# A change to a kernel

A Trainium2 kernel in raw Bass. Each change is traced through the code before it is run; then its result is given, and at the end why.

## The inputs

From the reference program:

~~~python
D_MODEL = 1024
BATCH = 1
SEQ = 512
DEPTH = 2
DEC_BATCH = 1
DEC_SEQ = 64
PAST_LEN = 1024
CHUNK = 64
N_MIXERS = 2
N_A = (DEPTH + 1) // 2
N_B = DEPTH // 2
SGU_CHUNK = 128
D_SGU = 2 * D_MODEL
SGU_GROUP_DIM = 128
SGU_GROUPS = D_SGU // SGU_GROUP_DIM
N_HEADS = 16
Q_LORA = 384
KV_LORA = 256
NOPE_DIM = 64
ROPE_DIM = 32
V_DIM = 64
QK_DIM = NOPE_DIM + ROPE_DIM
ATTN_SCALE = 1.0 / math.sqrt(QK_DIM)
ROPE_BASE = 10000.0
Q_BLOCK = 128
D_FF = 4 * D_MODEL
EPS = 1e-6
NEG_INF = -1e30
kernel_name = 'streaming_sgu_mla_hybrid_step'
_drawn_inputs = setup_inputs
def setup_inputs(seed: int = 0) -> dict:
    key = jax.random.key(seed)
    ks = jax.random.split(key, 24)
    def nrm(k, shape, scale):
        return jax.random.normal(k, shape, jnp.float32) * scale
    def gain(k, shape):
        return 1.0 + 0.1 * jax.random.normal(k, shape, jnp.float32)
    return {
        'x_prompt': nrm(ks[0], (BATCH, SEQ, D_MODEL), 1.0),
        'x_sample': nrm(ks[1], (DEC_BATCH, DEC_SEQ, D_MODEL), 1.0),
        'cache_kv_latent': nrm(ks[2], (N_B, DEC_BATCH, PAST_LEN, KV_LORA), 1.0),
        'cache_k_rope': nrm(ks[3], (N_B, DEC_BATCH, PAST_LEN, ROPE_DIM), 1.0),
        'mix_norm_g': gain(ks[4], (DEPTH, D_MODEL)),
        'mlp_norm_g': gain(ks[5], (DEPTH, D_MODEL)),
        'sgu_w_in': nrm(ks[6], (N_A, D_MODEL, 2 * D_SGU), D_MODEL ** -0.5),
        'sgu_norm_g': gain(ks[7], (N_A, D_SGU)),
        'sgu_w_s': nrm(ks[8], (N_A, SGU_GROUPS, SGU_CHUNK, SGU_CHUNK), 0.5 * SGU_CHUNK ** -0.5),
        'sgu_b_s': gain(ks[9], (N_A, SGU_GROUPS, SGU_CHUNK)),
        'sgu_w_out': nrm(ks[10], (N_A, D_SGU, D_MODEL), D_SGU ** -0.5),
        'mla_w_in': nrm(ks[11], (N_B, D_MODEL, Q_LORA + KV_LORA + ROPE_DIM), D_MODEL ** -0.5),
        'mla_q_norm_g': gain(ks[12], (N_B, Q_LORA)),
        'mla_kv_norm_g': gain(ks[13], (N_B, KV_LORA)),
        'mla_w_uq': nrm(ks[14], (N_B, Q_LORA, N_HEADS * QK_DIM), Q_LORA ** -0.5),
        'mla_w_ukv': nrm(ks[15], (N_B, KV_LORA, N_HEADS * (NOPE_DIM + V_DIM)), KV_LORA ** -0.5),
        'mla_q_nope_g': gain(ks[16], (N_B, NOPE_DIM)),
        'mla_q_rope_g': gain(ks[17], (N_B, ROPE_DIM)),
        'mla_k_nope_g': gain(ks[18], (N_B, NOPE_DIM)),
        'mla_k_rope_g': gain(ks[19], (N_B, ROPE_DIM)),
        'mla_w_o': nrm(ks[20], (N_B, N_HEADS * V_DIM, D_MODEL), (N_HEADS * V_DIM) ** -0.5),
        'mlp_w_up': nrm(ks[21], (DEPTH, D_MODEL, D_FF), D_MODEL ** -0.5),
        'mlp_w_down': nrm(ks[22], (DEPTH, D_FF, D_MODEL), D_FF ** -0.5),
    }
def setup_inputs(seed=0):
    import zlib
    import numpy as np
    out = dict(_drawn_inputs(seed))
    spreads = {}
    factors = {'cache_k_rope': 3.539,
     'mla_q_norm_g': 8.0,
     'mla_q_nope_g': 8.0,
     'mla_q_rope_g': 8.0,
     'mla_k_nope_g': 8.0}
    for name, (base, spread) in spreads.items():
        noise = np.random.default_rng([zlib.crc32(name.encode()), seed]).standard_normal(out[name].shape)
        drawn = base * np.exp(spread * noise) if base else spread * noise
        out[name] = jnp.asarray(drawn.astype(out[name].dtype))
    for name, factor in factors.items():
        out[name] = (out[name] * factor).astype(out[name].dtype)
    return out
~~~

## The kernel

This version passes the check below. Parts that the changes do not touch are left out, as marked.

~~~python
from contextlib import ExitStack
import numpy as np
import concourse.bass as bass
from concourse import mybir
F32 = mybir.dt.float32
F32R = mybir.dt.float32r
ALU = mybir.AluOpType
ACT = mybir.ActivationFunctionType
AX_X = mybir.AxisListType.X
P = 128
D = 1024
KD = D // P
SEQ, DEC, PAST = 512, 64, 1024
T = SEQ + DEC
TH = T // 2
NT = 5
# ... lines 17 to 21 left out
HEADS, NOPE, ROPE, VD = 16, 64, 32, 64
QK = NOPE + ROPE
QL, KL = 384, 256
KEYS = SEQ + PAST + DEC
# ... lines 26 to 30 left out
HG = 4
# ... lines 32 to 44 left out
PAIRS = 4
# ... lines 46 to 66 left out
PIECES, PV = [], []
# ... lines 68 to 75 left out
NP, NV = len(PIECES), len(PV)
# ... lines 77 to 141 left out
def build_trunk(nc, xt, gains, stream, ws, bs, sgu_gcol, sgu_grow, cache_ct, cache_krt, lat_g, q_nope_g,
                q_rope_g, k_nope_g, rope_cs, mask_rows, out_x, out_kv, out_kr, out_v):
    with ExitStack() as ctx:
# ... lines 145 to 160 left out
        kT = place("kT", [P, HG, KEYS], F32, a_at)
# ... lines 162 to 200 left out
        sq_sum = scratch("sq_sum", [P, T])
        act_t = scratch("act_t", [P, 2, T])
# ... lines 203 to 246 left out
        ps = ctx.enter_context(nc.psum_tensor("ps", [P, 8, 512], F32))
# ... lines 248 to 258 left out
        unit_done = sem_of("unit_done")
# ... lines 260 to 271 left out
        x_sq = sem_of("x_sq")
        first_sq = sem_of("first_sq")
        first_sq_added = sem_of("first_sq_added")
        sq_added = sem_of("sq_added")
# ... lines 276 to 307 left out
        lat_turned = sem_of("lat_turned")
        lat_hi = sem_of("lat_hi")
        lat_split = sem_of("lat_split")
        kr_turned = sem_of("kr_turned")
        kr_set = sem_of("kr_set")
# ... lines 313 to 388 left out
            at = (2 if pair == 0 else 5) * 512
            return ps[:].rearrange("p b c -> p (b c)")[:, at:at + SKEYS]
# ... lines 391 to 397 stand in the diff
            if n == 0:
                return [(side[:, 0:DEC], SEQ, T)]
            if n == 1:
                return [(bank, 0, SEQ)]
            if n == 2:
                return [(side[:, 0:DEC], SEQ, T), (side[:, P:2 * P], 0, P)]
            return [(bank[:, P:SEQ], P, SEQ)]
        def latent_target(L):
            t = L % NT
# ... lines 407 to 409 left out
        def take_piece(eng, copy, p, g, piece_set):
            item, tiles = PIECES[p]
            w = len(tiles) * P
            eng.wait_ge(piece_turned, g * NP + (p + 1))
            if p >= DEEP:
                eng.wait_ge(pv_done, g * NV + (pv_of(p - DEEP) + 1))
            copy(turned[:, p % DEEP, 0:w], ps[:, PIECE_BANK + p % RING, 0:w]).then_inc(piece_set, 1)
# ... lines 417 to 422 left out
        def _(sp):
# ... lines 424 to 427 left out
            def plain(first, end, lows):
                for unit in range(first, end):
                    sp.wait_ge(split_lo, unit - first + lows + 1)
                    sp.dma_start(raw[:, unit % SLOTS, :], stream[unit]).then_inc(raw_loaded[unit % SLOTS], 16)
            def quarter(q, unit0, low0, dve_low0, last):
                for j in range(4, 12):
                    sp.wait_ge(split_lo, q * Q_LOW + (low0 - 4 + j - 3))
                    sp.dma_start(raw[:, j % SLOTS, :], stream[q * 16 + (unit0 + j)]).then_inc(raw_loaded[j % SLOTS], 16)
                for j in range(12, 16 if last else 20):
                    i = (j - 12) // 2
                    sp.wait_ge(split_lo, q * Q_LOW + (low0 + 4 + (i + 1) * len(POOL_LOW)))
                    sp.wait_ge(low_set, q * Q_DVE_LOW + (dve_low0 + (i + 1) * len(DVE_LOW)))
                    sp.dma_start(raw[:, j % SLOTS, :], stream[q * 16 + (unit0 + j)]).then_inc(raw_loaded[j % SLOTS], 16)
# ... lines 441 to 447 left out
        def _(pool):
# ... lines 449 to 460 left out
            def split(u, n, i, first=False, done_shift=0, high_shift=0):
                if not first:
# ... lines 463 to 465 left out
                    pool.wait_ge(unit_done, units)
                pool.wait_ge(raw_loaded[u], 16 if first else loads)
                nc.gpsimd.tensor_scalar(w_hi[:, u, :], raw[:, u, :], 1.0, 0.0, ALU.mult, ALU.add).then_inc(split_hi, 1)
# ... lines 469 to 473 left out
            nc.gpsimd.tensor_scalar(w_hi[:, 0, left], raw[:, 0, left], 1.0, 0.0, ALU.mult, ALU.add).then_inc(first_half, 1)
# ... lines 475 to 477 left out
            nc.gpsimd.tensor_scalar(w_hi[:, 0, right], raw[:, 0, right], 1.0, 0.0, ALU.mult, ALU.add).then_inc(split_hi, 1)
# ... lines 479 to 481 left out
            for u in range(1, SLOTS):
                split(u, u, 0, first=True)
            LATER = dict(done_shift=D_IN - U_IN, high_shift=-(U_IN - U_MLP0))
            with pool.Fori(1, U_MLP0 // SLOTS + 1, 1) as i:
                for u in range(SLOTS):
                    split(u, i * SLOTS + u, i)
            def low_unit(j, cast):
                u = j % SLOTS
# ... lines 490 to 508 stand in the diff
            def rope_products(tiles, rows):
                n = tiles.stop - tiles.start
                part = q_tok[0:rows, tiles, :, NOPE:QK]
                a, b = rope_a[0:rows, tiles], rope_b[0:rows, tiles]
                def table(which, lo, hi):
                    return cs_q[0:rows, which, tiles, lo:hi].unsqueeze(2).broadcast_to([rows, n, HG, hi - lo])
                h = ROPE // 2
                nc.gpsimd.tensor_tensor(a, part, table(0, 0, ROPE), ALU.mult).then_inc(q_step, 1)
                nc.gpsimd.tensor_tensor(b[:, :, :, 0:h], part[:, :, :, h:ROPE], table(1, 0, h),
# ... lines 518 to 520 left out
            with pool.Fori(0, NG, 1) as g:
# ... lines 522 to 529 left out
                for steps, tiles, rows in ((8, slice(0, 4), P), (11, slice(4, 5), DEC)):
                    rope_products(tiles, rows)
                    pool.wait_ge(q_step, g * 11 + steps)
                    nc.gpsimd.tensor_tensor(q_tok[0:rows, tiles, :, NOPE:QK], rope_a[0:rows, tiles],
                                            rope_b[0:rows, tiles], ALU.add).then_inc(q_ready, 1)
# ... lines 535 to 543 left out
        def _(pe):
# ... lines 545 to 549 left out
            def feature_tile(u, f, n, operand, ready, count, middle=None):
# ... lines 551 to 564 left out
                last.then_inc(unit_done, 1)
            H = (h_hi, h_lo)
            HID = (hid_hi, hid_lo)
            def norm_sums(s):
                if s == 0:
                    pe.wait_ge(first_sq_added, 2 * KD)
                else:
                    pe.wait_ge(sq_added, 9 * s + 1)
# ... lines 573 to 588 left out
            def token_chunk(chunk, parity, first_unit, width, between=None, h_count=None, tiles=None,
                            halves_apart=False, pack=False):
                for j in range(1 if h_count == 0 else 0, 4):
# ... lines 592 to 594 left out
                    for t in range(NT):
                        if j == 0:
# ... lines 597 to 600 left out
                            if tiles is not None and t in (0, 3):
                                pe.wait_ge(tile_read, tiles + (1 if t == 0 else 2))
# ... lines 603 to 634 left out
            token_chunk(0, 0, 0, 512, h_count=0,
                        between={2: lambda: norm_sums(0)})
# ... lines 637 to 669 left out
            def product(i, p, op, bank, opens, ready):
                for k in range(PAIRS):
# ... lines 672 to 674 left out
                    out, first, last = ps[:, bank, 0:TH], opens and k == 0, k == PAIRS - 1
# ... lines 676 to 680 left out
                done.then_inc(unit_done, 1)
            def mlp(f0, l0, dve_l0, b0, h_count, s, spread_n):
# ... lines 683 to 719 left out
                with pe.Fori(1, 4, 1) as q:
# ... lines 721 to 725 left out
            def turn_latents(pieces):
                for L in pieces:
                    t = L % NT
# ... lines 729 to 744 stand in the diff
                for p in pieces:
                    pe.reg_mov(filled, g * pieces_by(p) + (p // 2 + 1))
                    pe.wait_ge(ident_set, 1)
                    pe.wait_ge(piece_set(p), filled)
                if waited:
                    pe.reg_mov(freed, g * NO + waited)
                    pe.wait_ge(ident_set, 1)
                    pe.wait_ge(out_read, freed)
                elif n == 0:
                    pe.reg_mov(freed, g * KT_N + KT_N)
                    pe.wait_ge(ident_set, 1)
                    pe.wait_ge(vals_set, freed)
                for m, kt in enumerate(PIECES[pieces[0]][1]):
                    for hh in range(2):
                        h = 2 * a + hh
                        to = slice(hh * VD, hh * VD + VD)
                        if kind == "prompt":
                            bank = SAMPLE_OUT if (a, blk) == (1, 0) else PROMPT_OUT
                            at = P if (a, blk) == (1, 0) else blk * P
                            last = nc.tensor.matmul(ps[to, bank, at:at + P], vals[:, kt, h * VD:(h + 1) * VD],
                                                    turned[:, pieces[hh] % DEEP, m * P:(m + 1) * P],
                                                    start=(kt == 0), stop=(kt == blk), skip_group_check=True)
                        else:
                            w = min(P, SKEYS - kt * P)
                            last = nc.tensor.matmul(ps[to, SAMPLE_OUT, 0:DEC], vals[0:w, 4 + kt, h * VD:(h + 1) * VD],
                                                    turned[0:w, pieces[0] % DEEP, m * P + hh * DEC:m * P + hh * DEC + DEC],
                                                    start=(kt == 0), stop=(kt == 8), skip_group_check=True)
                last.then_inc(pv_done, 1)
# ... lines 773 to 781 stand in the diff
                            pe.wait_ge(piece_odd, g * (NP - EVEN_PIECES))
                        last = three(ps[0:ROWS[t], q_bank(t, first), 0:HG * QK], cqT_hi[:, k, cols(t)], cqT_lo[:, k, cols(t)],
# ... lines 784 to 794 stand in the diff
                pe.wait_ge(split_lo, g * 4 + (L_GRP + 4))
                def turn_keys(j):
                    r = key_rows(j)
# ... lines 798 to 807 left out
                for j in range(KT_N):
# ... lines 809 to 814 left out
                    elif not first:
                        pe.wait_ge(out_read, g * NO)
                    elif j == 1:
# ... lines 818 to 820 left out
                        last = three(ps[0:r, key_bank(j), :], cT_hi[:, k, keys], cT_lo[:, k, keys],
                                     w_hi[:, 3, w], w_lo[:, 3, w], k == 0, k == 1)
# ... lines 823 to 829 stand in the diff
                            out = ps[0:QK, 0, t * P:(t + 1) * P] if t < 4 else ps[0:QK, 1, 0:DEC]
                            last = nc.tensor.transpose(out, krr[0:rk, t, :], ident[0:rk, 0:rk])
                            if t >= 3:
# ... lines 833 to 839 stand in the diff
                            pe.reg_mov(freed, g * NT + (t - 1))
                        pe.wait_ge(ident_set, 1)
# ... lines 842 to 844 left out
                        for h in range(HG):
                            last = nc.tensor.transpose(ps[0:QK, t % 2, h * P:h * P + rq], q_tok[0:rq, t, h, :],
# ... lines 847 to 895 left out
                def turn(p):
                    item, tiles = PIECES[p]
# ... lines 898 to 941 left out
            def o_parts(ks, last=False):
# ... lines 943 to 947 left out
                if last:
                    done.then_inc(unit_done, 1)
# ... lines 950 to 962 left out
        def _(dve):
            def norm_stats(s):
                dve.wait_ge(stat_summed, s + 1)
                nc.vector.tensor_scalar(var_tok[:, 0:4], ps[:, STAT, 0:4], 1.0 / D, EPS, ALU.mult,
                                        ALU.add).then_inc(var_set, 1)
                nc.vector.tensor_scalar(var_tok[0:DEC, 4:5], ps[0:DEC, STAT, 4:5], 1.0 / D, EPS, ALU.mult,
                                        ALU.add).then_inc(var_set, 1)
# ... lines 970 to 978 left out
            def fold_samples(n, out, bank):
                width = out.shape[1]
                dve.wait_ge(fold_set, n + 1)
                nc.vector.tensor_tensor(out, ps[0:DEC, bank, 0:width], mixed[0:DEC, 0:width], ALU.add).then_inc(folded, 1)
            def clear_sums():
                nc.vector.memset(sq_sum[:], 0.0).then_inc(sq_added, 1)
            def low_part(m, s, nth=None):
                nth = m if nth is None else nth
                dve.wait_ge(h_hi_set, nth + (8 * s + 1))
                xm, hm, lm = x[:, ds(m, 1), :], h_hi[:, ds(m, 1), :], h_lo[:, ds(m, 1), :]
                nc.vector.scalar_tensor_tensor(out=lm, in0=xm, scalar=gains_sb[:, s, ds(m, 1)],
                                               in1=hm.bitcast(F32), op0=ALU.mult,
                                               op1=ALU.subtract).then_inc(h_ready, 1)
            def add_square(m, slot, s, nth=None):
                nth = m if nth is None else nth
                dve.wait_ge(x_sq, nth + (8 * s - 7))
                dve.wait_ge(sq_added, nth + (9 * s - 7))
# ... lines 996 to 1001 stand in the diff
            def next_operand(m, slot, s, nth=None):
                low_part(m, s, nth)
                add_square(m, slot, s, nth)
            def add_to_x(u, m, f, n):
                dve.wait_ge(unit_done, n + 1)
                dve.wait_ge(tile_read, f + 2)
                xm = x[:, ds(m, 1), :].rearrange("p o (n c) -> p (o n) c", n=2)
                nc.vector.tensor_tensor(xm, tile_psum(u % 2), xm, ALU.add).then_inc(tile_read, 1)
# ... lines 1010 to 1014 left out
            for n in range(2 * KD):
# ... lines 1016 to 1019 left out
                else:
                    dve.wait_ge(sq_added, 1)
                nc.vector.tensor_tensor(half, ps[:, 5 + n % 3, 0:TH], half, ALU.add).then_inc(first_sq_added, 1)
# ... lines 1023 to 1032 left out
            nc.vector.tensor_scalar(ss_v1[:], ss_v1[:], 1.0 / DS, EPS, ALU.mult, ALU.add).then_inc(rms_v_step, 1)
# ... lines 1034 to 1043 left out
            def gate(half):
                dve.wait_ge(half_loaded, half * 48 + 48)
                with dve.Fori(0, 2, 1) as i:
                    for u in range(4):
# ... lines 1048 to 1053 left out
                        dve.wait_ge(unit_done, f + (U_SGU + 1))
# ... lines 1055 to 1063 left out
                        nc.vector.scalar_tensor_tensor(
                            out=mixed[:, 0:SEQ].rearrange("p (c i) -> p c i", c=4),
                            in0=ps[:, b, :].rearrange("p (c i) -> p c i", c=4), scalar=sgu_g[:, ds(g, 1)],
                            in1=bias.broadcast_to([P, 4, P]), op0=ALU.mult, op1=ALU.add).then_inc(mix_read, 1)
                        nc.vector.scalar_tensor_tensor(
                            out=mixed[:, SEQ:T].unsqueeze(1), in0=ps[:, b + 1:b + 2, 0:DEC],
                            scalar=sgu_g[:, ds(g, 1)], in1=bias[:, :, 0:DEC], op0=ALU.mult,
                            op1=ALU.add).then_inc(mix_read, 1)
                        dve.wait_ge(u_set, g + 1)
                        dve.wait_ge(mix_read, g * 2 + 6)
                        nc.vector.tensor_tensor(mixed[:], mixed[:], act_t[:, slot, :], ALU.mult).then_inc(y_set, 1)
# ... lines 1075 to 1093 left out
            def mlp(f0, d0, unit0, l0, dve_l0, cast0, sum0, t0, b0, sq0, s, spread_n, last_s):
# ... lines 1095 to 1097 left out
                def add_weights(q, i, n):
# ... lines 1099 to 1103 left out
                    if n == 0:
                        dve.wait_ge(lifted, q * PAIRS + (sum0 // 4 + i + 1))
                        nc.vector.tensor_tensor(s1, s1, a22, ALU.add).then_inc(w_sum_set, 1)
# ... lines 1107 to 1120 left out
                def low_block(q, i, b):
                    dve.wait_ge(w_cast, q * Q_CAST + (cast0 + 4 + PRODUCTS * i + b + 1))
# ... lines 1123 to 1128 left out
                def up(q):
                    for j in range(8):
                        i, second = j // 2, j % 2
                        dve.wait_ge(unit_done, q * QUARTER + (d0 + j + 1))
# ... lines 1133 to 1164 left out
                def down(q, next_s=None):
                    for i in range(PAIRS):
# ... lines 1167 to 1169 left out
                        def add(p, m, cols, bank):
                            dve.wait_ge(unit_done, p0 + (p + 1))
                            dve.wait_ge(tile_read, e0 + p)
                            nc.vector.tensor_tensor(x[:, m, cols], ps[:, bank, 0:TH], x[:, m, cols],
                                                    ALU.add).then_inc(tile_read, 1)
# ... lines 1175 to 1177 left out
                        def end_sums(n):
                            if i + 1 < PAIRS:
                                add_weights(q, i + 1, n)
                        first, second = slice(0, TH), slice(TH, T)
                        if next_s is not None and i == 0:
                            clear_sums()
                        add(0, i + 4, second, Z)
                        if i == 0:
                            low_operand(q, PAIRS - 1, 2, slice(4, 7), slice(5, 8))
                        end_sums(2)
# ... lines 1188 to 1206 stand in the diff
                        dve.wait_ge(unit_done, p0 + 7)
                        dve.wait_ge(tile_read, e0 + 6)
                        nc.vector.tensor_tensor(halves(x[:, i + 4, :]),
                                                ps[:, X, 0:TH].unsqueeze(1).broadcast_to([P, 2, TH]),
                                                halves(x[:, i + 4, :]), ALU.add).then_inc(tile_read, 1)
                    if next_s is not None:
                        low_part(7, next_s, 7)
                        add_last_squares(next_s)
# ... lines 1215 to 1222 left out
            nc.vector.memset(krr[:, :, 0:NOPE], 0.0).then_inc(krr_step, 1)
            nc.vector.scalar_tensor_tensor(out=gq_col[0:NOPE, :], in0=gq_col[0:NOPE, :], scalar=SCALE,
                                           in1=gk_col[0:NOPE, :], op0=ALU.mult, op1=ALU.mult).then_inc(gq_step, 1)
            nc.vector.memset(gq_col[NOPE:QK, :], SCALE).then_inc(gq_step, 1)
# ... lines 1227 to 1238 left out
            def norm_latents(which, steps, roots, sums_wanted):
                parts = [(0, QL), (QL, KL), (QL + KL, ROPE)]
                dve.wait_ge(ss_lat_set, sums_wanted)
                for w in which:
                    nc.vector.tensor_scalar(ss_lat[:, w, :], ss_lat[:, w, :], 1.0 / parts[w][1], EPS, ALU.mult,
                                            ALU.add).then_inc(lat_step, 1)
# ... lines 1245 to 1255 left out
                                                       op1=ALU.mult).then_inc(lat_ready, 1)
            def split_latents(pieces):
                for L in pieces:
# ... lines 1259 to 1267 stand in the diff
                dve.wait_ge(lat_ready, 3 * NT)
                for tiles, r in ((slice(0, 4), P), (slice(4, 5), DEC)):
                    k_in = lat[0:r, tiles, QL + KL:QL + KL + ROPE]
                    a, b = rope_a[0:r, tiles, 0, :], rope_b[0:r, tiles, 0, :]
                    nc.vector.tensor_tensor(a, k_in, cs_sb[0:r, 0, tiles, :], ALU.mult).then_inc(krr_step, 1)
                    nc.vector.tensor_tensor(b[:, :, 0:half], k_in[:, :, half:ROPE], cs_sb[0:r, 1, tiles, 0:half],
                                            ALU.mult).then_inc(krr_step, 1)
                    nc.vector.tensor_tensor(b[:, :, half:ROPE], k_in[:, :, 0:half], cs_sb[0:r, 1, tiles, half:ROPE],
                                            ALU.mult).then_inc(krr_step, 1)
                dve.wait_ge(krr_step, 7)
# ... lines 1278 to 1283 stand in the diff
            def low_out(n, g):
                kt = g * 2 + n // 2
                dve.wait_ge(out_hi, g * NO + (n + 1))
                for src, lo, hi in out_part(n):
                    last = nc.vector.tensor_tensor(hid_lo[:, ds(kt, 1), lo:hi], src.unsqueeze(1),
# ... lines 1289 to 1291 left out
            def head_group(g, first):
# ... lines 1293 to 1303 left out
                def query_step(n):
                    if n == 0:
                        dve.wait_ge(q_step_d, g * 9 + 5)
                        nc.vector.tensor_tensor(ss_q2[:], ss_q[:, :, :, 0], ss_q[:, :, :, 1],
                                                ALU.add).then_inc(q_step_d, 1)
                    elif n == 1:
                        dve.wait_ge(q_step_d, g * 9 + 6)
                        nc.vector.tensor_scalar(ss_q[:, :, :, 0:2], ss_q2[:].unsqueeze(3).broadcast_to([P, NT, HG, 2]),
                                                1.0 / NOPE, EPS, ALU.mult, ALU.add).then_inc(q_step_d, 1)
                        nc.vector.tensor_scalar(ss_q[:, :, :, 2], ss_q[:, :, :, 2], 1.0 / ROPE, EPS, ALU.mult,
                                                ALU.add).then_inc(q_step_d, 1)
# ... lines 1315 to 1320 left out
                def norm_keys(j):
# ... lines 1322 to 1325 left out
                    nc.vector.tensor_tensor(
                        k_norm[0:r, j % 3], ps[0:r, key_bank(j), 0:HG * NOPE].rearrange("p (h c) -> p h c", h=HG),
                        inv_k[0:r, j % 2].unsqueeze(2).broadcast_to([r, HG, NOPE]), ALU.mult).then_inc(k_ready, 1)
                def take_queries(t):
                    r = ROWS[t]
                    dve.wait_ge(q_turned, g * NT + (t + 1))
                    nc.vector.tensor_scalar(
                        qT[0:QK, :, cols(t)], ps[0:QK, t % 2, :].rearrange("p (h c) -> p h c", h=HG)[:, :, 0:r],
                        gq_col[0:QK, 0:1], None, ALU.mult).then_inc(qT_set, 1)
# ... lines 1335 to 1353 left out
                for j in range(KT_N):
# ... lines 1355 to 1359 left out
                    nc.vector.reduce_sum(ss_k[0:r, j % 2], k_sq[0:r, j % 2].rearrange("p (h c) -> p h c", h=HG),
                                         AX_X).then_inc(k_summed, 1)
# ... lines 1362 to 1367 stand in the diff
                invert_key_roots(KT_N - 1)
                norm_keys(KT_N - 1)
                for step, n in ORDER:
                    if step == "score" and n:
# ... lines 1372 to 1374 left out
                        elif n == SAMPLE_ITEM + 4:
# ... lines 1376 to 1411 left out
        def _(act):
# ... lines 1413 to 1419 left out
            def copy_low_half(bank, width):
                nc.scalar.copy(mixed[0:DEC, 0:width], ps[DEC:2 * DEC, bank, 0:width]).then_inc(fold_set, 1)
# ... lines 1422 to 1429 left out
            def square(m, slot, late=None):
                to = act_t[:, slot, :] if late is None else late_sq[:, late, :]
                nc.scalar.activation(to.unsqueeze(1), x[:, ds(m, 1), :], ACT.Square).then_inc(x_sq, 1)
# ... lines 1433 to 1438 left out
            def norm_take(n):
                act.wait_ge(rms_spread, n + 1)
                a, b = spread_banks(n)
                nc.scalar.copy(rms_bc[:, 0:SEQ], ps[:, a, :]).then_inc(rms_bc_set, 1)
                nc.scalar.copy(rms_bc[:, SEQ:T], ps[:, b, 0:DEC]).then_inc(rms_bc_set, 1)
# ... lines 1444 to 1460 left out
            nc.scalar.copy(h_pair[:, :, 0:DEC], h_hi[:, :, SEQ:T]).then_inc(pair_set, 1)
# ... lines 1462 to 1467 left out
            for c in range(4):
# ... lines 1469 to 1471 left out
                for t in (range(NT) if c == 3 else (3, 4, 0, 1, 2)):
# ... lines 1473 to 1475 left out
                    else:
                        act.wait_ge(unit_done, c * 4 + 4)
# ... lines 1478 to 1489 left out
            def gate(half):
                with act.Fori(0, 2, 1) as i:
                    for u in range(4):
# ... lines 1493 to 1495 left out
                        nc.scalar.activation(act_t[:, u % 2, :], act_t[:, u % 2, :], ACT.Gelu).then_inc(u_set, 1)
                        act.wait_ge(y_set, g + 1)
                        nc.scalar.copy(hid_hi[:, ds(m, 1), :], mixed[:].unsqueeze(1)).then_inc(hid_hi_set, 1)
# ... lines 1499 to 1511 left out
            def mlp(f0, d0, unit0, dve_l0, cast0, sum0, t0, b0, sq0, s, spread_n, last_s):
                norm_root(s)
                norm_take(spread_n)
                def cast_unit(q, j):
                    u = j % SLOTS
                    act.wait_ge(raw_loaded[u], q * 64 + loads_of(unit0 + j))
                    nc.scalar.copy(w_hi[:, u, :], raw[:, u, :]).then_inc(w_cast, 1)
                def cast_block(q, i, b):
# ... lines 1520 to 1524 left out
                    nc.scalar.copy(block_of(w_hi, b), factor(i, b)).then_inc(w_cast, 1)
                def lift(q, i):
# ... lines 1527 to 1530 left out
                    nc.scalar.copy(ps[:, S1_BANK, :], raw[:, slot, 0:512]).then_inc(lifted, 1)
                def cast_operand(i, ops, tmp):
                    nc.scalar.copy(op_hi[:, ops, i, :], hb[:, tmp, :]).then_inc(hid_hi_set, 1)
# ... lines 1534 to 1555 left out
                def down(q, next_s, to_come):
                    for i in range(PAIRS):
                        p0 = q * QUARTER + (d0 + 8 + PRODUCTS * i)
                        e0 = q * QUARTER + (f0 + 8 + PRODUCTS * i + 3)
                        for b in range(PRODUCTS):
                            if i + 1 < PAIRS:
                                act.wait_ge(unit_done, p0 + (b + 1))
                                cast_block(q, i + 1, b)
                                if b == 4 and i + 2 < PAIRS:
                                    lift(q, i + 2)
                            elif b in (1, 3, 5, 6) and to_come:
                                act.wait_ge(unit_done, p0 + (b + 1))
# ... lines 1568 to 1573 stand in the diff
                            act.wait_ge(stored, 16)
                            operand_and_square(i + 4, 1, next_s, i if i + 1 < PAIRS else None)
                        elif not to_come:
# ... lines 1577 to 1579 left out
                with act.Fori(0, 3, 1) as q:
# ... lines 1581 to 1588 left out
            for k in range(2):
                nc.scalar.copy(cT_hi[:, k, SEQ:SEQ + PAST], cache_raw[:, k, :]).then_inc(cache_hi, 1)
            norm_root(2)
            act.wait_ge(rms_set, 3)
            act.wait_ge(set_up, SETUPS)
            def take_latents(pieces):
                for L in pieces:
# ... lines 1596 to 1604 stand in the diff
                at, width = (0, QL) if c == 0 else (QL, KL + ROPE)
                for t in range(NT):
                    r = ROWS[t]
                    if t < NT - 1:
                        act.wait_ge(tok_done, 16 + 4 * c + t + 1)
                    else:
                        act.wait_ge(unit_done, D_IN + 4 * c + 4)
# ... lines 1612 to 1623 left out
            nc.scalar.activation(rms_lat[:, 1:3, :], ss_lat[:, 1:3, :], ACT.Sqrt).then_inc(rms_lat_set, 1)
            act.wait_ge(unit_done, D_GRP)
            act.dma_start(kT[NOPE:QK, :, SEQ:SEQ + PAST],
# ... lines 1627 to 1639 stand in the diff
                              lat[:, 0:4, QL:QL + KL]).then_inc(stored, 16)
                act.dma_start(out_kv[SEQ:T, :], lat[0:DEC, 4, QL:QL + KL]).then_inc(stored, 16)
                act.dma_start(out_kr[0:SEQ, :].rearrange("(t p) c -> p t c", p=P),
                              krr[:, 0:4, NOPE:QK]).then_inc(stored, 16)
                act.dma_start(out_kr[SEQ:T, :], krr[0:DEC, 4, NOPE:QK]).then_inc(stored, 16)
            def high_out(n, g):
                kt = g * 2 + n // 2
                act.wait_ge(stored, 16 * 5)
                act.wait_ge(pv_done, g * NV + ([PV.index(v) for v in PV if OUT_AFTER.get(v[:3], NO - 1) == n][-1] + 1))
# ... lines 1649 to 1651 left out
            def head_group(g, first):
# ... lines 1653 to 1656 left out
                for t in range(NT):
# ... lines 1658 to 1660 left out
                    else:
                        act.wait_ge(unit_done, g * 4 + (D_GRP + 3))
                    if t >= 2:
                        act.wait_ge(q_step_d, g * 9 + (t - 1))
                    nc.scalar.activation(q_sq[0:r, t % 2, :], ps[0:r, q_bank(t, first), 0:HG * QK], ACT.Square).then_inc(q_sq_set, 1)
                    nc.scalar.copy(q_tok[0:r, t].rearrange("p h c -> p (h c)"),
                                   ps[0:r, q_bank(t, first), 0:HG * QK]).then_inc(q_read, 1)
                def key_root(j):
                    act.wait_ge(k_summed, g * KT_N + (j + 1))
                    nc.scalar.activation(rms_k[:, j % 2], ss_k[:, j % 2], ACT.Sqrt, bias=eps_col[:, 0:1],
                                         scale=1.0 / NOPE).then_inc(rms_k_set, 1)
# ... lines 1672 to 1679 left out
                def take_values(j):
                    r = key_rows(j)
                    nc.scalar.copy(vals[0:r, j, :], ps[0:r, key_bank(j), HG * NOPE:512]).then_inc(vals_set, 1)
                for j in range(KT_N):
# ... lines 1684 to 1687 left out
                    else:
                        act.wait_ge(unit_done, g * 4 + (D_GRP + 4))
                    if j >= 2:
                        act.wait_ge(k_summed, g * KT_N + (j - 1))
                    nc.scalar.activation(k_sq[0:r, j % 2, :], ps[0:r, b, 0:HG * NOPE], ACT.Square).then_inc(k_sq_set, 1)
# ... lines 1693 to 1695 left out
                        act.wait_ge(q_step_d, g * 9 + 9)
                        nc.scalar.activation(rms_q[:], ss_q[:], ACT.Sqrt).then_inc(rms_q_set, 1)
                    if j >= 2:
# ... lines 1699 to 1705 stand in the diff
                    nc.scalar.activation(dst, src, ACT.Exp, bias=neg_max[:, at:at + 1],
                                         accum_out=sums[:, at:at + 1]).then_inc(probs_set, 1)
# ... lines 1708 to 1830 left out
~~~

## The check

Each version is built for the chip and then run in the instruction-level simulator with its race detector on. The run must end, and the outputs must be finite and agree with the reference within bounds. A version can fail by a data race, a semaphore race, a deadlock, NaN or inf, wrong values, a read of memory that it has not written, or a refusal by the build. The simulator fills memory that was never written with NaN and refuses most reads of bytes that still belong to an earlier tile.

## Change 1, to the kernel above

~~~diff
--- before.py
+++ after.py
@@ -391,7 +391,11 @@
         def q_bank(t, first):
             return (4 if first else 7, 2, 3, 0, 1)[t]
         def latent_bank(L):
-            return 2 + L % 3 if L < NT else 5 + (L - NT) % 3
+            return 2 + L % 3 if L < NT else 5 + (L - NT) // 2
+        def latent_col(L):
+            return 0 if L < NT else (L - NT) % 2 * 2 * P
+        def bank_mates(L):
+            return L + 1 if L < NT else min(2 * NT, L + 2 - (L - NT) % 2)
         def out_part(n):
             bank = ps[:, PROMPT_OUT, :]
             side = ps[:, SAMPLE_OUT, :]
@@ -490,19 +494,28 @@
                 pool.wait_ge(w_cast, cast)
                 nc.gpsimd.tensor_tensor(w_lo[:, u, :], raw[:, u, :], w_hi[:, u, :].bitcast(F32),
                                         ALU.subtract).then_inc(split_lo, 1)
-            def quarter(q, cast0, last):
+            def add_square(i, s):
+                pool.wait_ge(x_sq, 2 * i + (8 * s - 7))
+                pool.wait_ge(sq_added, i + (9 * s - 7))
+                nc.gpsimd.tensor_tensor(sq_sum[:], sq_sum[:], act_t[:, 0, :], ALU.add).then_inc(sq_added, 1)
+            def quarter(q, cast0, last, next_s=None):
                 for j in range(4):
                     low_unit(j, q * Q_CAST + (cast0 + j + 1))
                 for i in range(PAIRS):
+                    if next_s is not None and i >= 2:
+                        add_square(i - 2, next_s)
                     for b in POOL_LOW:
                         pool.wait_ge(w_cast, q * Q_CAST + (cast0 + 4 + PRODUCTS * i + b + 1))
                         nc.gpsimd.tensor_tensor(block_of(w_lo, b), factor(i, b), block_of(w_hi, b).bitcast(F32),
                                                 ALU.subtract).then_inc(split_lo, 1)
+                if next_s is not None:
+                    add_square(PAIRS - 2, next_s)
                 if not last:
                     for j in range(4):
                         low_unit(j, q * Q_CAST + (cast0 + 4 + PRODUCTS * PAIRS + j + 1))
-            with pool.Fori(0, 4, 1) as q:
+            with pool.Fori(0, 3, 1) as q:
                 quarter(q, 0, False)
+            quarter(3, 0, False, 2)
             with pool.Fori(U_IN // SLOTS + 1, U_GRP // SLOTS + 1, 1) as i:
                 for u in range(SLOTS):
                     split(u, i * SLOTS + u, i, **LATER)
@@ -729,16 +742,17 @@
                     r = ROWS[t]
                     n_k, at = (3, 0) if L < NT else (2, QL)
                     pe.wait_ge(lat_ready, L + 1)
-                    if L in (3, 4, 8, 9):
+                    if L in (3, 4):
                         pe.wait_ge(lat_split, L - 2)
+                    col = latent_col(L)
                     for k in range(n_k):
-                        last = nc.tensor.transpose(ps[:, latent_bank(L), k * P:k * P + r],
+                        last = nc.tensor.transpose(ps[:, latent_bank(L), col + k * P:col + k * P + r],
                                                    lat[0:r, t, at + k * P:at + (k + 1) * P], ident[0:r, 0:r])
                     last.then_inc(lat_turned, 1)
             token_chunk(4, 0, L_IN, QL, between={2: lambda: norm_sums(2)}, h_count=2 * KD, tiles=F_O, halves_apart=True)
             pe.wait_ge(var_set, 6)
             token_chunk(5, 1, L_IN + 4, KL + ROPE, halves_apart=True,
-                        between={1: lambda: turn_latents(range(0, 3)), 2: lambda: turn_latents(range(3, NT))})
+                        between={1: lambda: turn_latents(range(0, 2)), 2: lambda: turn_latents(range(2, NT))})
             def times_values(n, g):
                 kind, a, blk, pieces = PV[n]
                 waited = {("prompt", 1, 0): 1, ("prompt", 1, 1): 2}.get((kind, a, blk))
@@ -773,9 +787,11 @@
             def head_group(g, first):
                 if first:
                     pe.wait_ge(lat_split, NT)
-                for k in range(3):
+                everything = range(NT)
+                for k, tiles in ([(0, range(3)), (1, range(3)), (0, range(3, NT)), (1, range(3, NT)), (2, everything)] if first
+                                 else [(k, everything) for k in range(3)]):
                     pe.wait_ge(split_lo, g * 4 + (L_GRP + k + 1))
-                    for t in range(NT):
+                    for t in tiles:
                         if first and k == 0 and t == 3:
                             pe.wait_ge(tok_read, 10 + 30)
                         elif k == 0 and t == 1 and not first:
@@ -784,11 +800,12 @@
                                      w_hi[:, k, 0:HG * QK], w_lo[:, k, 0:HG * QK], k == 0, k == 2)
                         if k == 2 and t < NT - 1:
                             last.then_inc(q_done, 1)
-                    last.then_inc(unit_done, 1)
-                    if k == 1 and first:
-                        turn_latents(range(NT, 2 * NT))
-                    elif k == 0 and not first:
-                        times_values(NV - 1, g - 1)
+                    if NT - 1 in tiles:
+                        last.then_inc(unit_done, 1)
+                        if k == 1 and first:
+                            turn_latents(range(NT, 2 * NT))
+                        elif k == 0 and not first:
+                            times_values(NV - 1, g - 1)
                 if first:
                     pe.wait_ge(lat_split, 2 * NT)
                     pe.wait_ge(cache_split, 2)
@@ -823,7 +840,7 @@
                     last.then_inc(kv_done if j < KT_N - 1 else unit_done, 1)
                     if j >= 2:
                         turn_keys(j - 2)
-                    if first and j == 4:
+                    if first and j == 3:
                         pe.wait_ge(krr_step, 9)
                         for t in range(NT):
                             rk = ROWS[t]
@@ -833,7 +850,7 @@
                                 last.then_inc(kr_turned, 1)
                     for t in turns_behind(j):
                         if first and t == 0:
-                            pe.wait_ge(kr_set, 2)
+                            pe.wait_ge(kr_set, HG + 1)
                         rq = ROWS[t]
                         pe.reg_mov(filled, g * 2 + (1 if t < 4 else 2))
                         if t >= 2:
@@ -996,6 +1013,8 @@
                 nc.vector.tensor_tensor(sq_sum[:], sq_sum[:], act_t[:, slot, :], ALU.add).then_inc(sq_added, 1)
             def add_last_squares(s):
                 dve.wait_ge(x_sq, 8 * s)
+                dve.wait_ge(sq_added, 9 * s - 7 + PAIRS - 1)
+                nc.vector.tensor_tensor(sq_sum[:], sq_sum[:], act_t[:, 0, :], ALU.add).then_inc(sq_added, 1)
                 for n, sq in enumerate((late_sq[:, 0, :], late_sq[:, 1, :], late_sq[:, 2, :], act_t[:, 1, :])):
                     dve.wait_ge(sq_added, 9 * s - 7 + PAIRS + n)
                     nc.vector.tensor_tensor(sq_sum[:], sq_sum[:], sq, ALU.add).then_inc(sq_added, 1)
@@ -1188,19 +1207,16 @@
                         add(1, i, first, X)
                         if i + 1 < PAIRS:
                             low_block(q, i + 1, DVE_LOW[0])
-                        if next_s is not None and i:
-                            low_part(i + 3, next_s, 2 * i - 1)
                         add(2, i, first, Y)
                         end_sums(3)
                         add(3, i, second, Z)
                         add(4, i, second, X)
+                        if next_s is not None and i:
+                            low_part(i + 3, next_s, 2 * i - 1)
                         begin_sums(0)
                         add(5, i + 4, first, Y)
                         if next_s is not None:
                             low_part(i, next_s, 2 * i)
-                            dve.wait_ge(x_sq, 2 * i + (8 * next_s - 7))
-                            dve.wait_ge(sq_added, i + (9 * next_s - 7))
-                            nc.vector.tensor_tensor(sq_sum[:], sq_sum[:], act_t[:, 0, :], ALU.add).then_inc(sq_added, 1)
                         if i + 1 < PAIRS:
                             low_block(q, i + 1, DVE_LOW[1])
                         begin_sums(1)
@@ -1259,9 +1275,10 @@
                     r = ROWS[L % NT]
                     hi, lo, at = latent_target(L)
                     n_k = 3 if L < NT else 2
-                    dve.wait_ge(lat_hi, L + 1)
+                    col = latent_col(L)
+                    dve.wait_ge(lat_hi, bank_mates(L))
                     nc.vector.tensor_tensor(lo[:, :, at:at + r],
-                                            ps[:, latent_bank(L), 0:n_k * P].rearrange(
+                                            ps[:, latent_bank(L), col:col + n_k * P].rearrange(
                                                 "p (k c) -> p k c", k=n_k)[:, :, 0:r],
                                             hi[:, :, at:at + r].bitcast(F32), ALU.subtract).then_inc(lat_split, 1)
             def rotate_rope_key():
@@ -1278,6 +1295,13 @@
                 for tiles, r in ((slice(0, 4), P), (slice(4, 5), DEC)):
                     nc.vector.tensor_tensor(krr[0:r, tiles, NOPE:QK], rope_a[0:r, tiles, 0, :],
                                             rope_b[0:r, tiles, 0, :], ALU.add).then_inc(krr_step, 1)
+            def take_rope_key(h):
+                dve.wait_ge(kr_turned, 1)
+                nc.vector.tensor_copy(kT[NOPE:QK, h:h + 1, 0:SEQ], ps[NOPE:QK, 0:1, :]).then_inc(kr_set, 1)
+                if h == HG - 1:
+                    dve.wait_ge(kr_turned, 2)
+                    nc.vector.tensor_copy(kT[NOPE:QK, :, SEQ + PAST:KEYS],
+                                          ps[NOPE:QK, 1:2, 0:DEC].broadcast_to([ROPE, HG, DEC])).then_inc(kr_set, 1)
             norm_latents((0,), 0, 1, NT)
             split_latents(range(0, NT))
             norm_latents((1, 2), 2, 2, 3 * NT)
@@ -1362,6 +1386,8 @@
                     if j == 0:
                         for n in range(3):
                             query_step(n)
+                    if first and 4 <= j < 4 + HG:
+                        take_rope_key(j - 4)
                     for t in turns_behind(j):
                         take_queries(t)
                 prompt_max(0)
@@ -1568,6 +1594,7 @@
                                 cast_unit(q, 16 + b // 2)
                             if next_s is not None and b == 4:
                                 act.wait_ge(tile_read, e0 + 4)
+                                act.wait_ge(sq_added, i + (9 * next_s - 7))
                                 operand_and_square(i, 0, next_s)
                         if next_s is not None:
                             act.wait_ge(tile_read, e0 + 6)
@@ -1596,9 +1623,10 @@
                     r = ROWS[L % NT]
                     hi, lo, at = latent_target(L)
                     n_k = 3 if L < NT else 2
-                    act.wait_ge(lat_turned, L + 1)
+                    col = latent_col(L)
+                    act.wait_ge(lat_turned, bank_mates(L))
                     nc.scalar.copy(hi[:, :, at:at + r],
-                                   ps[:, latent_bank(L), 0:n_k * P].rearrange(
+                                   ps[:, latent_bank(L), col:col + n_k * P].rearrange(
                                        "p (k c) -> p k c", k=n_k)[:, :, 0:r]).then_inc(lat_hi, 1)
             parts = [(0, QL), (QL, KL), (QL + KL, ROPE)]
             for c in range(2):
@@ -1627,13 +1655,7 @@
                           cache_krt.unsqueeze(1).broadcast_to([ROPE, HG, PAST])).then_inc(rows_loaded, 16)
             act.dma_start(kT[QK:QK + 1, :, 0:SEQ], mask_rows[0:1]).then_inc(rows_loaded, 16)
             act.dma_start(qT[QK:QK + 1, :, 0:SEQ], mask_rows[1:2]).then_inc(rows_loaded, 16)
-            def take_rope_key():
-                act.wait_ge(kr_turned, 1)
-                nc.scalar.copy(kT[NOPE:QK, :, 0:SEQ],
-                               ps[NOPE:QK, 0:1, :].broadcast_to([ROPE, HG, SEQ])).then_inc(kr_set, 1)
-                act.wait_ge(kr_turned, 2)
-                nc.scalar.copy(kT[NOPE:QK, :, SEQ + PAST:KEYS],
-                               ps[NOPE:QK, 1:2, 0:DEC].broadcast_to([ROPE, HG, DEC])).then_inc(kr_set, 1)
+            def store_latents():
                 act.wait_ge(lat_ready, 3 * NT)
                 act.wait_ge(krr_step, 9)
                 act.dma_start(out_kv[0:SEQ, :].rearrange("(t p) c -> p t c", p=P),
@@ -1699,7 +1721,7 @@
                         take_keys(j - 2)
                     key_root(j)
                     if first and j == 5:
-                        take_rope_key()
+                        store_latents()
                 def exponentials(i, dst, src):
                     act.wait_ge(max_set, g * NI + (i + 1))
                     at = stat_of(i)
~~~

### Trace

1. Hunks in order.
   - `latent_bank`, `latent_col`, `bank_mates`: PSUM placement of pieces 5..9.
   - Pool: `add_square` on `sq_sum`, `act_t[:,0,:]`, `sq_added`. The quarter loop becomes three trips plus `quarter(3, 0, False, 2)`.
   - PE `turn_latents`: column offset, fewer waits, split 2+3 instead of 3+2.
   - PE `head_group`: order of (k, tiles) in the first group.
   - PE: rope-key transposes at j == 3; `kr_set` wait is HG + 1.
   - DVE `add_last_squares`: one more add.
   - DVE `down`: `low_part` moved, square add removed.
   - DVE `split_latents`: column and wait. New `take_rope_key(h)`, called at j = 4..7.
   - ACT: wait on `sq_added` before `operand_and_square(i, 0, ...)`; `take_latents` column and wait; `take_rope_key` becomes `store_latents`.

2. Latent placement. For L = 0..4 the banks are 2,3,4,2,3 at column 0, as before. For L = 5..9 they are 5,5,6,6,7 at columns 0,256,0,256,0. With `n_k` = 2 a piece spans 256 fp32 columns, so a pair fills 0..511 of one 2 KiB bank. No overlap.

3. Could ACT or DVE touch a bank that PE still writes? `bank_mates` gives 7,7,9,9,10 for L = 5..9. ACT reads bank 5 after `lat_turned` 7, when both transposes are complete. DVE reads it after `lat_hi` 7, when both ACT copies are complete. Bank 6 needs 9 and bank 7 needs 10. The Trainium skill's PSUM page says two engines in one bank and quadrant collide even for two reads; these waits keep them apart. A second transpose clears bits and not data, so its mate survives.

4. The dropped waits for L = 8, 9 guarded reuse of banks 5 and 6 under the old modulo. Pieces 5..9 no longer reuse the columns of an earlier one of them. Pieces 3 and 4 still wait `lat_split` 1 and 2, for banks 2 and 3. Piece 2 moves to a later gap and uses bank 4, so nothing is written earlier than before.

5. First-group query order: (0; 0..2), (1; 0..2), (0; 3,4), (1; 3,4), (2; all). Tiles sit in banks 4,2,3,0,1. Each still sees k = 0 with start, then 1, then 2 with stop. `tok_read` 40 is still waited for at k = 0, t = 3, before bank 0 is written. `unit_done` rises only when tile 4 is in the list: three times, in order k = 0,1,2, each after the last use of that slot. Could (1; 0..2) need a unit that depends on `unit_done` of k = 0? Slots 0 and 1 are different, so the printed lines show no such tie. `turn_latents(5..9)` still follows the `tok_read` wait, as its (1; 3,4) trip comes later. The later groups keep the single list.

6. `sq_added` values for s = 2. `norm_sums(1)` waits 10 and `norm_sums(2)` waits 19. `clear_sums` brings 10 to 11. Pool i = 0 waits 11 and gives 12; i = 1 waits 12, gives 13; i = 2 waits 13, gives 14. DVE waits 14 and gives 15, then n = 0..3 wait 15..18 and give 16..19. Although Pool and DVE share the semaphore, each increment is behind the wait for the former count, so no wait can be met by another increment.

7. `x_sq` starts at 8 and rises slot 0, slot late, alternately: 9 for i = 0, 11, 13, 15. Pool waits 2i + 9 = 9, 11, 13. DVE waits 16 for the fourth. Before overwriting `act_t[:,0,:]` at i, ACT waits `sq_added` 11 + i, so for i = 1,2,3 the previous reader is done (12, 13, 14). The removed DVE adds were the only other readers of that slot here.

8. Can this ring of waits lock? ACT at i = 1, b = 4 needs count 12. Pool issues add 0 after its lows of blocks 0 and 1, whose casts ACT completed by the end of its i = 0; add 0 also needs `x_sq` 9, from ACT i = 0, and the clear. So it proceeds. ACT at i = 2 needs add 1, behind Pool's lows 2, cast by ACT in i = 1. ACT at i = 3 needs add 2, behind lows 3, cast in i = 2, and needs `x_sq` 13. Pool's trailing `low_unit` calls come later and are not needed by add 2. No cycle.

9. Operands of the Pool add are [P, T] fp32 in SBUF, legal on that engine. `q` = 3 as a plain integer gives the constants that the loop's last trip gave.

10. `low_part(i + 3)` moves from before `add(2)` to after `add(4)`. It reads x tile (i - 1) + 4, finished one iteration earlier, and still precedes `low_part(i)`, so `h_ready` keeps its order. It increments no `tile_read`, hence the `e0 + p` counts stand.

11. Rope-key transposes one j earlier write banks 0 and 1, which hold queries 3 and 4. Has ACT read them? ACT copies all five query tiles before its key loop. PE at j = 3 follows `turn_keys(1)`, which transposes a `k_norm` that DVE makes from ACT's key roots; the wait lines of `turn_keys` are left out. With that dependency ACT's FIFO queue puts the query reads first. `krr_step` 9 is still waited for.

12. `take_rope_key(h)`: output [32, 1, 512] and input [32, 1, 512], both from partition 64. At h = 3 the second copy is [32, 4, 64] from a broadcast of [32, 1, 64]. One PSUM input and a 4-byte SBUF output are legal. `kr_turned` 1 covers bank 0 and 2 covers bank 1. Increments are 4 + 1 = 5 = HG + 1. Columns 0..511 and 1536..1599 avoid the cached DMA range 512..1535. Earlier ACT uses of that memory are ordered through the key data that DVE consumes at j = 4.

13. PE waits for 5 before turning query 0 into bank 0. Does DVE's j = 7 need PE beyond that point? It needs key 7, which PE issues at j = 7 before its turns. So a first turn at j = 7 or later is live, while one at j = 5 or 6 would lock. The body of `turns_behind` is left out. The old wait on ACT's j = 5 copy shows only that it starts no earlier than 5. No printed line proves a cycle.

14. `store_latents` keeps `lat_ready` 15 and `krr_step` 9, which cover what the DMAs read; the dropped `kr_turned` waits covered PSUM only. The five `stored` increments' order is unchanged in the printed lines. Scores read kT after PE passed `kr_set` 5 in its own queue.

15. Weighed: the squares hand-off closes by counts 11..19, the shared latent banks by `bank_mates`. The riskiest new access is DVE's read of banks 0 and 1 up to j = 7, closed by `pe.wait_ge(kr_set, HG + 1)`, with the unseen `turns_behind` as the remaining doubt. The forecast is a pass.

Verdict before the run: it passes the check (chance of passing: 82 in 100).

### Result

The version passed the check.

## Why change 1 passed

A near version failed with a data race:

~~~text
RaceCondition: Single-core race (core 0)
WRITE(act_t_79) without proper synchronization with prior op READ(act_t_79) which is Pool instruction #219, but this WRITE is only synchronized with Pool instructions through #218.
Prior Instruction I-841 :  PL TensorTensor wait:S[sq_added]>=10 out=[dt.float32@sq_sum_78_set:[[576, 128], [1, 576]]] in=[dt.float32@sq_sum_78_set:[[576, 128], [1, 576]], dt.float32@act_t_79_set:[[1152, 128], [1, 576]]] op=AluOpType.add  update:S[sq_added]++1
Current Instruction I-11341 : ACT Activation out=[dt.float32@act_t_79_set:[[1152, 128], [1, 576]]] in=[dt.float32@x_49_set+576:[[4608, 128], [1, 576]], 0, 1, 0] func=ActivationFunctionType.Square  update:S[x_sq]++1
~~~

From that version to this one:

~~~diff
--- before.py
+++ after.py
@@ -497,5 +497,5 @@
             def add_square(i, s):
                 pool.wait_ge(x_sq, 2 * i + (8 * s - 7))
-                pool.wait_ge(sq_added, i + (9 * s - 8))
+                pool.wait_ge(sq_added, i + (9 * s - 7))
                 nc.gpsimd.tensor_tensor(sq_sum[:], sq_sum[:], act_t[:, 0, :], ALU.add).then_inc(sq_added, 1)
             def quarter(q, cast0, last, next_s=None):
@@ -1014,5 +1014,5 @@
             def add_last_squares(s):
                 dve.wait_ge(x_sq, 8 * s)
-                dve.wait_ge(sq_added, 9 * s - 8 + PAIRS - 1)
+                dve.wait_ge(sq_added, 9 * s - 7 + PAIRS - 1)
                 nc.vector.tensor_tensor(sq_sum[:], sq_sum[:], act_t[:, 0, :], ALU.add).then_inc(sq_added, 1)
                 for n, sq in enumerate((late_sq[:, 0, :], late_sq[:, 1, :], late_sq[:, 2, :], act_t[:, 1, :])):
@@ -1595,5 +1595,5 @@
                             if next_s is not None and b == 4:
                                 act.wait_ge(tile_read, e0 + 4)
-                                act.wait_ge(sq_added, i + (9 * next_s - 8))
+                                act.wait_ge(sq_added, i + (9 * next_s - 7))
                                 operand_and_square(i, 0, next_s)
                         if next_s is not None:
~~~

The change moves three of the adds into `sq_sum` from DVE to Pool, so a buffer that ACT refills, `act_t[:, 0, :]`, now has its reader on another engine. The riskiest spot is that refill, and the base of the `sq_added` counts carries it.

`norm_sums(1)` waits for `9 * s + 1` = 10, so 10 is reached before the clear for s = 2. `clear_sums` makes 11. Pool's `i + (9 * s - 7)` waits for 11, 12, 13 and leaves 12, 13, 14. DVE's `9 * s - 7 + PAIRS - 1` waits for 14. ACT's `i + (9 * next_s - 7)` at i = 1 waits for 12, which only Pool's first add brings.

In the near version all three used `- 8`. Its message shows the Pool add with `wait:S[sq_added]>=10`, a value that stands before the clear. ACT at i = 1 then waited for 11, which the clear alone can supply, so the `Square` write was ordered only through Pool #218 and not the add, #219. The rule comes from the code and the message: a wait protects a read only if its value cannot be reached before that read is complete. With 10, the wait on `sq_added` no longer placed Pool's add behind the clear; the message names no race between those two, only the one on `act_t`.

On a chip. No chip run of this version is shown, and a pass in the simulator leaves that open.

The trace in hindsight. The forecast was right. Steps 6 and 7 decided it: counts 11 to 19 and the refill waits 12, 13, 14 recount correctly, and they are the lines in which the near version differs. Step 11 rested on the left-out waits of `turn_keys`, and step 13 on the left-out body of `turns_behind`; the pass settles for the checker that no race on banks 0 and 1 and no lock on `kr_set` arises. Step 5's doubt about unit ties is settled the same way.

To carry over. When part of a chain of adds counted on one semaphore moves to another engine, recount from the clear's increment, and check that the refill's wait value cannot be reached without the moved reader's own increment.
